# A change to a kernel

A Trainium2 kernel in raw Bass. Each change is traced through the code before it is run; then its result is given, and at the end why.

## The inputs

From the reference program:

~~~python
D_MODEL = 1024
BATCH = 1
SEQ = 512
DEPTH = 1
DEC_BATCH = 1
DEC_SEQ = 256
PAST_LEN = 128
HEAD_DIM = 64
N_HEADS_A = 8
N_HEADS_B = 8
N_KV_B = 2
WIDTH_A = N_HEADS_A * HEAD_DIM
WIDTH_B = N_HEADS_B * HEAD_DIM
KV_WIDTH_B = N_KV_B * HEAD_DIM
MIX_WIDTH = WIDTH_A + WIDTH_B
DILATED_PATTERNS = ((128, 1), (512, 4), (2048, 16))
GRID_W = 64
ROPE_THETA = 10000.0
Q_BLOCK = 128
LN_EPS = 1e-5
RMS_EPS = 1e-6
NEG_BIG = -1e30
DEEPNORM_ALPHA = (2.0 * DEPTH) ** 0.25
DEEPNORM_BETA = (8.0 * DEPTH) ** -0.25
IN_SIZES = (WIDTH_A, WIDTH_A, WIDTH_A, WIDTH_A, WIDTH_B, KV_WIDTH_B, KV_WIDTH_B, WIDTH_B)
IN_WIDTH = 4 * WIDTH_A + 2 * WIDTH_B + 2 * KV_WIDTH_B
IN_SPLITS = tuple(int(v) for v in np.cumsum(IN_SIZES)[:-1])
kernel_name = "hymba_dilated_gqa_axial_encoder"
_drawn_inputs = setup_inputs
def setup_inputs(seed: int = 0) -> dict:
    key = jax.random.key(seed)
    ks = jax.random.split(key, 8)
    x_prompt = jax.random.normal(ks[0], (BATCH, SEQ, D_MODEL), jnp.float32)
    x_sample = jax.random.normal(ks[1], (DEC_BATCH, DEC_SEQ, D_MODEL), jnp.float32)
    col_scale = np.concatenate([
        np.ones(WIDTH_A), np.ones(WIDTH_A), np.full(WIDTH_A, DEEPNORM_BETA), np.ones(WIDTH_A),
        np.ones(WIDTH_B), np.ones(KV_WIDTH_B), np.full(KV_WIDTH_B, DEEPNORM_BETA), np.ones(WIDTH_B),
    ]).astype(np.float32)
    w_in = jax.random.normal(ks[2], (DEPTH, D_MODEL, IN_WIDTH), jnp.float32) * (D_MODEL ** -0.5)
    w_in = w_in * jnp.asarray(col_scale)[None, None, :]
    w_out = jax.random.normal(ks[3], (DEPTH, MIX_WIDTH, D_MODEL), jnp.float32) * (MIX_WIDTH ** -0.5) * DEEPNORM_BETA
    q_norm = 1.0 + 0.02 * jax.random.normal(ks[4], (DEPTH, HEAD_DIM), jnp.float32)
    k_norm = 1.0 + 0.02 * jax.random.normal(ks[5], (DEPTH, HEAD_DIM), jnp.float32)
    ln_g = 1.0 + 0.02 * jax.random.normal(ks[6], (DEPTH, D_MODEL), jnp.float32)
    ln_b = 0.02 * jax.random.normal(ks[7], (DEPTH, D_MODEL), jnp.float32)
    return {"x_prompt": x_prompt, "x_sample": x_sample, "w_in": w_in, "w_out": w_out,
            "q_norm": q_norm, "k_norm": k_norm, "ln_g": ln_g, "ln_b": ln_b}
def setup_inputs(seed=0):
    import zlib
    import numpy as np
    out = dict(_drawn_inputs(seed))
    spreads = {}
    factors = {'q_norm': 27.684, 'k_norm': 22.899, 'ln_g': 7.48, 'ln_b': 7.843}
    for name, (base, spread) in spreads.items():
        noise = np.random.default_rng([zlib.crc32(name.encode()), seed]).standard_normal(out[name].shape)
        drawn = base * np.exp(spread * noise) if base else spread * noise
        out[name] = __import__('jax').numpy.asarray(drawn.astype(out[name].dtype))
    for name, factor in factors.items():
        out[name] = (out[name] * factor).astype(out[name].dtype)
    return out
~~~

## The kernel

This version passes the check below. Parts that the changes do not touch are left out, as marked.

~~~python
import math
from contextlib import ExitStack
import numpy as np
import concourse.bass as bass
from concourse import mybir
F32 = mybir.dt.float32
F32R = mybir.dt.float32r
ALU = mybir.AluOpType
ACT = mybir.ActivationFunctionType
AX = mybir.AxisListType
P = 128
D_MODEL = 1024
SEQ, DEC_SEQ = 512, 256
HEAD_DIM = 64
N_HEADS_A, N_HEADS_B, N_KV_B = 8, 8, 2
WIDTH_A, WIDTH_B, KV_WIDTH = N_HEADS_A * HEAD_DIM, N_HEADS_B * HEAD_DIM, N_KV_B * HEAD_DIM
DILATED_PATTERNS = ((128, 1), (512, 4), (2048, 16))
GRID_W = 64
# ... lines 19 to 23 left out
QT = SEQ // P
ST = DEC_SEQ // P
TILES = QT + ST
TOK = TILES * P
KT = D_MODEL // P
CW = 256
HPC = CW // HEAD_DIM
IN_WIDTH = 4 * WIDTH_A + 2 * WIDTH_B + 2 * KV_WIDTH
IN_CHUNKS, OUT_CHUNKS = IN_WIDTH // CW, D_MODEL // CW
COL = dict(qa=0, ka=WIDTH_A, va=2 * WIDTH_A, qb=3 * WIDTH_A, kb=3 * WIDTH_A + WIDTH_B,
           vb=3 * WIDTH_A + WIDTH_B + KV_WIDTH)
H_WIDTH = COL["vb"] + KV_WIDTH
CHUNKS = IN_CHUNKS + OUT_CHUNKS
ORDER = [10, 8, 11, 9, 12, 0, 2, 4, 6, 1, 3, 5, 7]
KEYS_B = 10
ALONE = 3
NORM, ROPE, VALUE, GATE = range(4)
KIND = {8: NORM, 9: NORM, 10: NORM, 11: GATE, 12: GATE, 0: ROPE, 1: ROPE, 2: ROPE, 3: ROPE,
        4: VALUE, 5: VALUE, 6: GATE, 7: GATE}
HOME = {10: COL["kb"], 8: COL["qb"], 9: COL["qb"] + CW, 11: 4, 12: 6, 0: 0, 1: CW, 2: 2 * CW, 3: 3 * CW,
# ... lines 44 to 55 stand in the diff
C_IDENT, C_MASK = 0, P
C_COSA = C_MASK + MASK_W
C_SINA = C_COSA + QT * HEAD_DIM
C_COSB = C_SINA + QT * HEAD_DIM
C_SINB = C_COSB + QT * HEAD_DIM
C_W = C_SINB + QT * HEAD_DIM
def shape_constants():
    c = np.zeros((P, C_W), np.float32)
    c[:, C_IDENT:C_IDENT + P] = np.eye(P, dtype=np.float32)
    dist = np.arange(P)[:, None] - np.arange(MASK_W)[None, :] + (QT - 1) * P
# ... lines 66 to 68 left out
    def angles(pos, dim):
# ... lines 70 to 73 left out
        return np.cos(a), np.sin(a) * sign
    pos = np.arange(SEQ)
    cos_a, sin_a = angles(pos, HEAD_DIM)
    rows, cols = angles(pos // GRID_W, HEAD_DIM // 2), angles(pos % GRID_W, HEAD_DIM // 2)
    cos_b, sin_b = (np.concatenate([r, k], -1) for r, k in zip(rows, cols))
    for at, table in ((C_COSA, cos_a), (C_SINA, sin_a), (C_COSB, cos_b), (C_SINB, sin_b)):
        c[:, at:at + QT * HEAD_DIM] = table.reshape(QT, P, HEAD_DIM).transpose(1, 0, 2).reshape(P, -1)
    return c
def head_columns(j):
    if j < N_HEADS_B:
        kv = j // (N_HEADS_B // N_KV_B)
        return (COL["qb"] + 64 * j, COL["kb"] + 64 * kv, COL["vb"] + 64 * kv,
# ... lines 86 to 91 stand in the diff
        def sb(name, shape, dt=F32):
            return ctx.enter_context(nc.sbuf_tensor(name, shape, dt))
        def sem(name):
            return ctx.enter_context(nc.semaphore(name))
        t_hi = sb("t_hi", [P, KT, TOK], F32R)
        t_lo = sb("t_lo", [P, KT, TOK], F32R)
        w_hi = sb("w_hi", [P, RING, 2, CW], F32R)
        w_lo = sb("w_lo", [P, RING, 2, CW], F32R)
        q_st = sb("q_st", [P, 2, TOK], F32R)
        k_hi = sb("k_hi", [P, 2, TOK], F32R)
# ... lines 102 to 133 stand in the diff
        bank = [ctx.enter_context(nc.psum_tensor(f"bank{i}", [P, 512], F32)) for i in range(8)]
        acc, s_ps, pt_ps, o_ps, t_ps = bank[0:2], bank[2:4], bank[4:6], bank[6], bank[7]
        x_loaded = [sem(f"x_loaded{t}") for t in range(TILES)]
        consts_loaded = sem("consts_loaded")
        norms_loaded = sem("norms_loaded")
        raw_loaded = [sem(f"raw_loaded{i}") for i in range(RAW)]
        hi_done = sem("w_hi_done")
        lo_done = sem("w_lo_done")
        tables_ready = sem("tables_ready")
        pool_consts = sem("pool_consts")
        xt_written, xt_hi, xt_lo = sem("xt_written"), sem("xt_hi"), sem("xt_lo")
        acc_ready = sem("acc_ready")
        act_evacuated, dve_evacuated = sem("act_evacuated"), sem("dve_evacuated")
        tanh_done = sem("tanh_done")
        products_ready, rope_added = sem("products_ready"), sem("rope_added")
        squared, summed, rstd_ready, normed = sem("squared"), sem("summed"), sem("rstd_ready"), sem("normed")
        pool_step, dve_step = sem("pool_step"), sem("dve_step")
        t_written, t_hi_done, t_lo_done = sem("t_written"), sem("t_hi_done"), sem("t_lo_done")
        v_split, keys_doubled = sem("v_split"), sem("keys_doubled")
# ... lines 153 to 159 stand in the diff
        xres_loaded = sem("xres_loaded")
        ln_loaded = sem("ln_loaded")
        stats_ready, ln_rstd, ln_normed, ln_scaled, y_ready = (
            sem("stats_ready"), sem("ln_rstd"), sem("ln_normed"), sem("ln_scaled"), sem("y_ready"))
        stored = sem("stored")
        block = ctx.enter_context(nc.Block())
        AHEAD = (IN_CHUNKS + 1) * SLICES + RAW
        def kind_of(c):
            return KIND[ORDER[c]] if c < IN_CHUNKS else None
        parts = [2 * (CW // P) if kind_of(c) == GATE else TILES for c in range(CHUNKS)]
        items = [(c, n) for c in range(CHUNKS) for n in range(parts[c])]
        index = {item: i for i, item in enumerate(items)}
        IN_ITEMS = index[(IN_CHUNKS, 0)]
        evac = []
        n_act = n_dve = n_rot = 0
        for c, n in items:
# ... lines 176 to 181 left out
            else:
                n_dve += 1
                evac.append((dve_evacuated, n_dve))
        gates = [item for item in items if kind_of(item[0]) == GATE]
        ropes = [item for item in items if kind_of(item[0]) in (NORM, ROPE)]
        norm_chunks = [c for c in range(IN_CHUNKS) if kind_of(c) == NORM]
        beside = [item for item in items if ALONE <= item[0] < IN_CHUNKS]
        def items_at(u):
            lo, hi = (min(len(beside), v * len(beside) // BESIDE_STEPS) for v in (u, u + 1))
            return beside[lo:hi]
        def chunk_end(list_, w_chunk):
            c = ORDER.index(w_chunk)
            return sum(1 for item in list_ if item[0] <= c)
        def copies_through(w_chunk):
            c = ORDER.index(w_chunk)
            return evac[index[(c, parts[c] - 1)]][1]
        def heads_chunk(j, what):
            if j < N_HEADS_B:
                return {"q": 8 + j // HPC, "k": KEYS_B, "v": KEYS_B}[what]
            return {"q": 0, "k": 2, "v": 4}[what] + (j - N_HEADS_B) // HPC
# ... lines 202 to 208 stand in the diff
                w, at, order = w_in, ORDER[c] * CW, list(range(KT))
            else:
                w, at, order = w_out, (c - IN_CHUNKS) * CW, split_order
            return w[:, at:at + CW].rearrange("(k p) n -> p k n", p=P), order
        def x_rows(t):
            return x_prompt[t * P:(t + 1) * P, :] if t < QT else x_sample[(t - QT) * P:(t - QT + 1) * P, :]
        def y_rows(t):
            return y_prompt[t * P:(t + 1) * P, :] if t < QT else y_sample[(t - QT) * P:(t - QT + 1) * P, :]
        own_kv = [j == 0 or head_columns(j)[4] != head_columns(j - 1)[4] for j in range(HEADS)]
# ... lines 218 to 220 left out
        for j in range(HEADS - 1):
            for n, b in enumerate(staging(j + 1)):
                steps[UNITS * j + (0, 2, 3)[n]].append(b)
# ... lines 224 to 227 left out
        staged = [t_count[staging(j)[-1]] + 1 for j in range(HEADS)]
        split_order = [*range(N_HEADS_A // 2, KT), *range(N_HEADS_A // 2)]
        split_at, step = {}, BESIDE_STEPS
        for e in split_order[:-1]:
            heads_mixed = 0 if e >= N_HEADS_A // 2 else UNITS * (N_HEADS_B + 2 * e + 2) + LAG + 1
            step = max(step, heads_mixed)
# ... lines 234 to 244 stand in the diff
        def _(sp):
            def load_slice(g):
                if g >= RAW:
                    sp.wait_ge(lo_done, g - RAW + 1)
                c, s = divmod(g, SLICES)
                source, order = chunk_source(c)
# ... lines 251 to 259 left out
            sp.wait_ge(t_written, staged[HEADS - 1])
            sp.wait_ge(v_split, HEADS // 2 + N_KV_B)
            for t in range(TILES):
                sp.dma_start(h[:, t, 0:D_MODEL], x_rows(t)).then_inc(xres_loaded, 16)
            for n, src in enumerate((ln_g, ln_b)):
                for k in range(2):
                    sp.dma_start(h[:, 2 * n + k, 2 * WIDTH_A:3 * WIDTH_A],
                                 src[None, k * 512:(k + 1) * 512].to_broadcast([P, 512])).then_inc(ln_loaded, 16)
            for g in range(AHEAD, CHUNKS * SLICES):
                load_slice(g)
            for t in range(TILES):
                for n in range(2):
                    sp.wait_ge(y_ready, 2 * t + n + 1)
                    cols = slice(n * 512, (n + 1) * 512)
                    sp.dma_start(y_rows(t)[:, cols], h[:, t, cols]).then_inc(stored, 16)
            sp.wait_ge(stored, 2 * 16 * TILES)
        @block.tensor
        def _(pe):
            def transpose_batch(dst, pieces):
                for n, src in enumerate(pieces):
                    ins = nc.tensor.transpose(dst[0:src.shape[-1], n * P:(n + 1) * P], src, ident)
                return ins
            def x_transposes(t):
                pe.wait_ge(x_loaded[t], 16)
                for b in range(2):
# ... lines 285 to 287 left out
                    transpose_batch(pt_ps[i % 2], [h[:, t, (4 * b + n) * P:(4 * b + n + 1) * P] for n in range(4)]) \
                        .then_inc(xt_written, 1)
            def project(c, n):
                i = index[(c, n)]
                if i >= 2:
                    pe.wait_ge(*evac[i - 2])
                for m, k in enumerate(chunk_source(c)[1]):
# ... lines 295 to 299 left out
                    w_h, w_l = w_hi[:, g % RING, m % 2, :], w_lo[:, g % RING, m % 2, :]
                    if kind_of(c) == GATE:
                        e, cols = n // 2, slice(0, SEQ) if n % 2 == 0 else slice(SEQ, TOK)
                        a_hi, a_lo = w_h[:, e * P:(e + 1) * P], w_l[:, e * P:(e + 1) * P]
                        b_hi, b_lo = t_hi[:, k, cols], t_lo[:, k, cols]
                        out = acc[i % 2][:, 0:cols.stop - cols.start]
                    else:
                        a_hi, a_lo = t_hi[:, k, n * P:(n + 1) * P], t_lo[:, k, n * P:(n + 1) * P]
                        b_hi, b_lo = w_h, w_l
                        out = acc[i % 2][:, 0:CW]
                    nc.tensor.matmul(out, a_lo, b_hi, start=(m == 0), stop=False)
                    nc.tensor.matmul(out, a_hi, b_lo, start=False, stop=False)
                    ins = nc.tensor.matmul(out, a_hi, b_hi, start=False, stop=(m == KT - 1))
                    if n == parts[c] - 1 and m % 2 == 1 and m < KT - 1:
                        ins.then_inc(slice_used, 1)
                ins.then_inc(acc_ready, 1)
            def t_batch(b):
# ... lines 317 to 319 left out
                qc, kc, _, _, kv, _ = head_columns(b[1])
                if b[0] == "q":
                    pe.wait_ge(rope_added, chunk_end(ropes, heads_chunk(b[1], "q")))
                    pieces = [h[:, t, qc:qc + HEAD_DIM] for t in range(QT)]
                elif b[0] == "k":
                    pe.wait_ge(keys_doubled, kv + 1)
                    pieces = [k_two[:, t, :] for t in range(QT)]
                else:
                    pieces = [h[:, QT + t, qc:qc + HEAD_DIM] for t in range(ST)]
                    if own_kv[b[1]]:
                        pieces += [k_two[:, QT + t, :] for t in range(ST)]
                transpose_batch(t_ps, pieces).then_inc(t_written, 1)
            def scores(u):
                j, k = divmod(u, UNITS)
                kv = head_columns(j)[4]
# ... lines 335 to 340 left out
                if k < QT:
                    nc.tensor.matmul(out[:], q[:, k * P:(k + 1) * P], k_lo[:, kv % 2, 0:SEQ], start=True, stop=False)
                    ins = nc.tensor.matmul(out[:], q[:, k * P:(k + 1) * P], k_hi[:, kv % 2, 0:SEQ],
                                           start=False, stop=True)
                else:
                    for t in range(ST):
                        o = out[:, t * DEC_SEQ:(t + 1) * DEC_SEQ]
                        lhs = q[:, SEQ + t * P:SEQ + (t + 1) * P]
                        nc.tensor.matmul(o, lhs, k_lo[:, kv % 2, SEQ:TOK], start=True, stop=False)
                        ins = nc.tensor.matmul(o, lhs, k_hi[:, kv % 2, SEQ:TOK], start=False, stop=True)
                ins.then_inc(s_ready, 1)
            def prob_transposes(u):
                pe.wait_ge(scaled, u + 1)
                if u >= 2:
# ... lines 355 to 380 stand in the diff
            for t in range(TILES):
                if t + 1 < TILES:
                    x_transposes(t + 1)
                pe.wait_ge(xt_lo, 2 * t + 2)
                project(0, t)
            for c in range(1, ALONE):
                for n in range(parts[c]):
                    project(c, n)
            for b in first:
                t_batch(b)
            for u in range(STEPS):
                if u < NU:
                    scores(u)
                for b in steps[u]:
# ... lines 395 to 402 stand in the diff
                for n in range(parts[c]):
                    project(c, n)
        def t_destination(b):
            j = b[1]
            kv = head_columns(j)[4]
            if b[0] == "q":
                return [(0, SEQ, q_st[0:HEAD_DIM, j % 2, 0:SEQ])]
            if b[0] == "k":
                return [(0, SEQ, k_hi[:, kv % 2, 0:SEQ])]
            out = [(0, DEC_SEQ, q_st[0:HEAD_DIM, j % 2, SEQ:TOK])]
            if own_kv[j]:
                out.append((DEC_SEQ, 2 * DEC_SEQ, k_hi[:, kv % 2, SEQ:TOK]))
            return out
        @block.scalar
        def _(act):
            act.dma_start(cst[:], consts[:, :]).then_inc(consts_loaded, 16)
            act.dma_start(norms[:, 0, :], q_norm[None, :].to_broadcast([P, HEAD_DIM])).then_inc(norms_loaded, 16)
            act.dma_start(norms[:, 1, :], k_norm[None, :].to_broadcast([P, HEAD_DIM])).then_inc(norms_loaded, 16)
            def weights_high(g):
                act.wait_ge(raw_loaded[g % RAW], 16 * (g // RAW + 1))
                if g >= RING:
                    c, s = divmod(g - RING, SLICES)
                    if s < SLICES - 1:
                        act.wait_ge(slice_used, (SLICES - 1) * c + s + 1)
                    else:
                        act.wait_ge(acc_ready, index[(c, parts[c] - 1)] + 1)
                nc.scalar.activation(w_hi[:, g % RING, :, :], raw[:, g % RAW, :, :], ACT.Copy).then_inc(hi_done, 1)
            def x_high(t):
                for b in range(2):
                    i = 2 * t + b
                    act.wait_ge(xt_written, i + 1)
                    nc.scalar.activation(t_hi[:, 4 * b:4 * b + 4, t * P:(t + 1) * P],
                                         pt_ps[i % 2][:].rearrange("p (n q) -> p n q", n=4), ACT.Copy) \
                        .then_inc(xt_hi, 1)
            def evacuate(c, n):
                i = index[(c, n)]
                kind = kind_of(c)
                if kind == ROPE:
                    return
                act.wait_ge(acc_ready, i + 1)
# ... lines 443 to 453 stand in the diff
                    nc.scalar.activation(h[:, n, at:at + CW], acc[i % 2][:, 0:CW], ACT.Copy).then_inc(act_evacuated, 1)
            def t_high(b):
                n = t_count[b]
                act.wait_ge(t_written, n + 1)
                if b[0] in ("q", "k"):
                    j = b[1]
                    if j >= 2:
                        act.wait_ge(s_ready, UNITS * (j - 1))
                for a, z, dst in t_destination(b):
                    ins = nc.scalar.activation(dst, t_ps[0:dst.shape[0], a:z], ACT.Copy)
                ins.then_inc(t_hi_done, 1)
            def exps(u):
                j, k = divmod(u, UNITS)
                act.wait_ge(s_masked, u + 1)
                rows = [(k, 0, SEQ)] if k < QT else [(QT + t, t * DEC_SEQ, (t + 1) * DEC_SEQ) for t in range(ST)]
                for t, a, z in rows:
                    s = prob[:, u % PRING, a:z]
                    ins = nc.scalar.activation(s, s, ACT.Exp, scale=-1.0, bias=nmax[:, j, t:t + 1],
                                               accum_out=den[:, j, t:t + 1])
# ... lines 473 to 481 stand in the diff
                    act.wait_ge(acc_ready, IN_ITEMS)
                j = 2 * e - N_HEADS_A if e >= N_HEADS_A // 2 else 2 * e + N_HEADS_B
                act.wait_ge(mixed, mixed_through(j + 1))
                nc.scalar.activation(t_hi[:, e, :], mix_t[:, e, :], ACT.Copy).then_inc(mix_hi, 1)
            for g in range(2):
                weights_high(g)
# ... lines 488 to 496 left out
            for c in range(1, ALONE):
                for n in range(parts[c]):
# ... lines 499 to 501 left out
            for b in first:
                t_high(b)
            for u in range(STEPS):
                for b in steps[u]:
                    t_high(b)
                if LAG <= u < NU + LAG:
# ... lines 508 to 513 stand in the diff
                    evacuate(c, n)
                if u in split_at:
                    split_mixed(split_order.index(split_at[u]))
            split_mixed(KT - 1)
            for g in range((IN_CHUNKS + 1) * SLICES, CHUNKS * SLICES):
                weights_high(g)
            for t in range(TILES):
                act.wait_ge(ln_rstd, t + 1)
                r = h[:, t, 0:D_MODEL]
                nc.scalar.activation(r, r, ACT.Identity, scale=lnr[:, t, 0:1], bias=lnr[:, t, 1:2]) \
                    .then_inc(ln_normed, 1)
        @block.vector
        def _(dve):
            links = [0]
            def after(ins):
                links[0] += 1
                ins.then_inc(dve_step, 1)
                dve.wait_ge(dve_step, links[0])
            def swap_halves(out, in_, tab, heads, block_w):
                n = HEAD_DIM // block_w
                w = block_w // 2
                for a, b in ((0, w), (w, 0)):
                    for k in range(n):
                        o = out.rearrange("p (m d) -> p m d", d=HEAD_DIM)[:, :, k * block_w + a:k * block_w + a + w]
                        i = in_.rearrange("p (m d) -> p m d", d=HEAD_DIM)[:, :, k * block_w + b:k * block_w + b + w]
                        tt = tab[:, None, k * block_w + a:k * block_w + a + w].to_broadcast([P, heads, w])
                        ins = nc.vector.tensor_tensor(o, i, tt, ALU.mult)
                return ins
            def heads_of(ap):
                return ap.rearrange("p (m d) -> p m d", d=HEAD_DIM)
            def x_low(t):
                for b in range(2):
                    i = 2 * t + b
                    dve.wait_ge(xt_hi, i + 1)
                    at = t_hi[:, 4 * b:4 * b + 4, t * P:(t + 1) * P]
                    nc.vector.tensor_tensor(t_lo[:, 4 * b:4 * b + 4, t * P:(t + 1) * P],
                                            pt_ps[i % 2][:].rearrange("p (n q) -> p n q", n=4),
                                            at.bitcast(F32), ALU.subtract).then_inc(xt_lo, 1)
            def rotate(src, cos, sin, heads, block_w, n):
                if n >= 2:
                    dve.wait_ge(rope_added, n - 1)
                nc.vector.tensor_tensor(heads_of(tmp_c[:, n % 2, 0:heads * HEAD_DIM]), heads_of(src),
                                        cos[:, None, :].to_broadcast([P, heads, HEAD_DIM]), ALU.mult)
                ins = swap_halves(tmp_s[:, n % 2, 0:heads * HEAD_DIM], src, sin, heads, block_w)
                ins.then_inc(products_ready, 1)
            def sums(c, t):
                i = norm_chunks.index(c)
                n = i * TILES + t
                dve.wait_ge(squared, n + 1)
                m = norm_heads(c)
# ... lines 564 to 570 stand in the diff
                at = HOME[ORDER[c]]
                src = h[:, t, at:at + m * HEAD_DIM]
                k = t if t < QT else t - QT
# ... lines 574 to 580 stand in the diff
                    m = gates.index((c, n))
                    cols = slice(0, SEQ) if n % 2 == 0 else slice(SEQ, TOK)
# ... lines 583 to 589 stand in the diff
                    rotate(acc[i % 2][:, 0:CW], table(C_COSA, n), table(C_SINA, n), HPC, HEAD_DIM,
                           ropes.index((c, n)))
            def mask_max(u):
                j, k = divmod(u, UNITS)
                is_a = head_columns(j)[5]
                dve.wait_ge(s_ready, u + 1)
                if u >= PRING:
                    dve.wait_ge(pt_ready, u - PRING + 1)
                rows = [(k, 0, SEQ)] if k < QT else [(QT + t, t * DEC_SEQ, (t + 1) * DEC_SEQ) for t in range(ST)]
                for t, a, z in rows:
                    if is_a:
                        m0 = C_MASK + (QT - 1 - (t if t < QT else t - QT)) * P
                        mask = cst[:, m0:m0 + z - a]
                    else:
                        mask = zero[:].to_broadcast([P, z - a])
                    ins = nc.vector.tensor_tensor_reduce(
                        out=prob[:, u % PRING, a:z], in0=s_ps[u % 2][:, a:z], in1=mask, scale=-SCALE,
                        scalar=-NEG_BIG, op0=ALU.add, op1=ALU.min, accum_out=nmax[:, j, t:t + 1])
# ... lines 608 to 614 stand in the diff
                dve.wait_ge(t_hi_done, n + 1)
                for a, z, dst in t_destination(b):
                    if b[0] == "k" or a:
                        kv = head_columns(b[1])[4]
                        lo = k_lo[:, kv % 2, 0:SEQ] if b[0] == "k" else k_lo[:, kv % 2, SEQ:TOK]
                        ins = nc.vector.tensor_tensor(lo, t_ps[:, a:z], dst.bitcast(F32), ALU.subtract)
                    else:
                        low = q_st[HEAD_DIM:P, b[1] % 2, 0:SEQ] if b[0] == "q" else \
                            q_st[HEAD_DIM:P, b[1] % 2, SEQ:TOK]
                        ins = nc.vector.tensor_tensor(low, t_ps[0:HEAD_DIM, a:z], dst.bitcast(F32), ALU.subtract)
                ins.then_inc(t_lo_done, 1)
            def invert(u):
                j, k = divmod(u, UNITS)
# ... lines 628 to 657 stand in the diff
                sums(0, t - 1)
            sums(0, TILES - 1)
            def after_projection(c, n):
                if kind_of(c) == NORM:
                    sums(c, n)
                if kind_of(c - 1) == NORM:
                    for t in late_tiles(c, n):
                        norm_and_rotate(c - 1, t)
                evacuate(c, n)
            for c in range(1, ALONE):
                for n in range(parts[c]):
# ... lines 669 to 671 left out
            for u in range(STEPS):
                if 1 <= u < NU + 1:
                    invert(u - 1)
                if u < NU:
                    mask_max(u)
                for b in steps[u]:
# ... lines 678 to 685 stand in the diff
            dve.wait_ge(mix_hi, KT)
            dve.wait_ge(mix_lo, KT - 1)
            nc.vector.tensor_tensor(t_lo[:, e, :], mix_t[:, e, :], t_hi[:, e, :].bitcast(F32), ALU.subtract) \
                .then_inc(mix_lo, 1)
            def residual(c, t):
                i = index[(IN_CHUNKS + c, t)]
                r = h[:, t, c * CW:(c + 1) * CW]
                dve.wait_ge(acc_ready, i + 1)
                after(nc.vector.scalar_tensor_tensor(out=r, in0=r, scalar=ALPHA, in1=acc[i % 2][:, 0:CW],
                                                     op0=ALU.mult, op1=ALU.add))
                nc.vector.bn_stats(stats[:, t, c, :], r).then_inc(dve_evacuated, 1)
                if c == OUT_CHUNKS - 1:
                    dve.wait_ge(*evac[i])
                    nc.vector.bn_aggr(mv[:, t, :], stats[:, t, :, :]).then_inc(stats_ready, 1)
            def affine(t):
                dve.wait_ge(ln_normed, t + 1)
                r = h[:, t, 0:512]
                after(nc.vector.tensor_tensor(r, r, h[:, 0, 2 * WIDTH_A:3 * WIDTH_A], ALU.mult))
                nc.vector.tensor_tensor(r, r, h[:, 2, 2 * WIDTH_A:3 * WIDTH_A], ALU.add).then_inc(y_ready, 1)
                dve.wait_ge(ln_scaled, t + 1)
                r = h[:, t, 512:D_MODEL]
                nc.vector.tensor_tensor(r, r, h[:, 3, 2 * WIDTH_A:3 * WIDTH_A], ALU.add).then_inc(y_ready, 1)
            dve.wait_ge(xres_loaded, 16 * TILES)
            dve.wait_ge(ln_loaded, 64)
            for c in range(OUT_CHUNKS):
                for t in range(TILES):
                    residual(c, t)
                    if c == OUT_CHUNKS - 1 and t >= 2:
# ... lines 714 to 717 left out
        def _(pool):
            links = [0]
            def after(ins):
                links[0] += 1
                ins.then_inc(pool_step, 1)
                pool.wait_ge(pool_step, links[0])
            def inverse_root(out, v, y, power):
                after(nc.gpsimd.tensor_tensor(y, v, power, ALU.pow))
                return newton(out, v, y)
            def newton(out, v, y):
                after(nc.gpsimd.tensor_tensor(out, y, y, ALU.mult))
                after(nc.gpsimd.tensor_tensor(out, out, v, ALU.mult))
                after(nc.gpsimd.tensor_scalar(out, out, -0.5, 1.5, ALU.mult, ALU.add))
                return nc.gpsimd.tensor_tensor(out, out, y, ALU.mult)
            def weights_low(g):
                pool.wait_ge(hi_done, g + 1)
                nc.gpsimd.tensor_tensor(w_lo[:, g % RING, :, :], raw[:, g % RAW, :, :],
                                        w_hi[:, g % RING, :, :].bitcast(F32), ALU.subtract).then_inc(lo_done, 1)
            def square(c, t):
# ... lines 737 to 743 stand in the diff
                if n >= 2:
                    pool.wait_ge(summed, n - 1)
                at = HOME[ORDER[c]]
                src = h[:, t, at:at + m * HEAD_DIM]
                nc.gpsimd.tensor_tensor(squares[:, n % 2, 0:m * HEAD_DIM], src, src, ALU.mult).then_inc(squared, 1)
            def head_views(c, t):
                i, m = norm_chunks.index(c), norm_heads(c)
                flat = slice(t * HPC, t * HPC + m)
                return ssq[:, i % 2, t, 0:m], rstd[:, i % 2, flat], scr[:, flat], half[:, 0:m]
            def head_power(c, t):
                i = norm_chunks.index(c)
                pool.wait_ge(summed, i * TILES + t + 1)
                v, _, y, power = head_views(c, t)
                after(nc.gpsimd.tensor_scalar(v, v, 1.0 / HEAD_DIM, RMS_EPS, ALU.mult, ALU.add))
                after(nc.gpsimd.tensor_tensor(y, v, power, ALU.pow))
            def head_rstd(c):
                i, m = norm_chunks.index(c), norm_heads(c)
# ... lines 761 to 764 left out
            def add_rotation(c, t):
                n = ropes.index((c, t))
                m = norm_heads(c)
                pool.wait_ge(products_ready, n + 1)
                if ORDER[c] in (0, 1, 2, 3):
                    pool.wait_ge(xt_written, 2 * TILES)
                at = HOME[ORDER[c]]
                nc.gpsimd.tensor_tensor(h[:, t, at:at + m * HEAD_DIM], tmp_c[:, n % 2, 0:m * HEAD_DIM],
                                        tmp_s[:, n % 2, 0:m * HEAD_DIM], ALU.add).then_inc(rope_added, 1)
            def split_values(j):
# ... lines 775 to 781 stand in the diff
                after(nc.gpsimd.tensor_scalar(hi, src, 1.0, 0.0, ALU.mult, ALU.add))
                nc.gpsimd.tensor_tensor(v_st[:, kv % 2, :, HEAD_DIM:2 * HEAD_DIM], src, hi.bitcast(F32),
                                        ALU.subtract).then_inc(v_split, 1)
            def double_keys(j):
                kc, kv, is_a = head_columns(j)[1], *head_columns(j)[4:6]
                pool.wait_ge(rope_added, chunk_end(ropes, heads_chunk(j, "k")))
                if kv:
# ... lines 789 to 791 left out
                nc.gpsimd.tensor_scalar(out, h[:, :, None, kc:kc + HEAD_DIM].to_broadcast([P, TILES, 2, HEAD_DIM]),
                                        1.0, 0.0, ALU.mult, ALU.add).then_inc(keys_doubled, 1)
            def scale(u):
                j, k = divmod(u, UNITS)
                pool.wait_ge(den_inverted, u + 1)
                rows = [(k, 0, SEQ)] if k < QT else [(QT + t, t * DEC_SEQ, (t + 1) * DEC_SEQ) for t in range(ST)]
                for t, a, z in rows:
                    s = prob[:, u % PRING, a:z]
                    ins = nc.gpsimd.tensor_scalar(s, s, den[:, j, t:t + 1], 0.5, ALU.mult, ALU.mult)
                ins.then_inc(scaled, 1)
            def mixed_low(n):
                e = split_order[n]
                pool.wait_ge(mix_hi, n + 1)
                nc.gpsimd.tensor_tensor(t_lo[:, e, :], mix_t[:, e, :], t_hi[:, e, :].bitcast(F32), ALU.subtract) \
# ... lines 806 to 832 left out
            for c in range(1, ALONE):
                for n in range(parts[c]):
# ... lines 835 to 837 left out
            for u in range(STEPS):
                j, k = divmod(u, UNITS)
                if 1 <= u < NU + 1:
                    scale(u - 1)
                if j + 1 < HEADS and own_kv[j + 1] and k == 0:
                    double_keys(j + 1)
                if j + 1 < HEADS and own_kv[j + 1] and k == 4:
# ... lines 845 to 847 left out
                if u in split_at:
                    mixed_low(split_order.index(split_at[u]))
            for g in range((IN_CHUNKS + 1) * SLICES, CHUNKS * SLICES):
                weights_low(g)
            def scale_second_half(t):
                pool.wait_ge(ln_normed, t + 1)
                r = h[:, t, 512:D_MODEL]
                nc.gpsimd.tensor_tensor(r, r, h[:, 1, 2 * WIDTH_A:3 * WIDTH_A], ALU.mult).then_inc(ln_scaled, 1)
            pool.wait_ge(ln_loaded, 64)
            for t in range(TILES):
                pool.wait_ge(stats_ready, t + 1)
                v, m = mv[:, t, 1:2], mv[:, t, 0:1]
                after(nc.gpsimd.tensor_scalar(lnr[:, t, 2:3], v, 1.0, LN_EPS, ALU.mult, ALU.add))
                after(inverse_root(lnr[:, t, 0:1], lnr[:, t, 2:3], lnr[:, t, 3:4], half[:, 0:1]))
                after(nc.gpsimd.tensor_tensor(lnr[:, t, 1:2], lnr[:, t, 0:1], m, ALU.mult))
                nc.gpsimd.tensor_scalar(lnr[:, t, 1:2], lnr[:, t, 1:2], -1.0, 0.0, ALU.mult, ALU.add) \
# ... lines 864 to 867 left out
def kernel(**inputs):
# ... lines 869 to 883 left out
    args += [nc.dram_tensor(n, (s, D_MODEL), F32, kind="ExternalOutput").ap()
             for n, s in (("y_prompt", SEQ), ("y_sample", DEC_SEQ))]
    build(nc, *args)
    r = run_bass_kernel_spmd(nc, [arrays], core_ids=[0])
    return (r.results[0]["y_prompt"].reshape(1, SEQ, D_MODEL), r.results[0]["y_sample"].reshape(1, DEC_SEQ, D_MODEL))
~~~

## The check

Each version is built for the chip and then run in the instruction-level simulator with its race detector on. The run must end, and the outputs must be finite and agree with the reference within bounds. A version can fail by a data race, a semaphore race, a deadlock, NaN or inf, wrong values, a read of memory that it has not written, or a refusal by the build. The simulator fills memory that was never written with NaN and refuses most reads of bytes that still belong to an earlier tile.

## Change 1, to the kernel above

~~~diff
--- before.py
+++ after.py
@@ -44,12 +44,13 @@
         4: 4 * CW, 5: 5 * CW, 6: 0, 7: 2}
 SLICES = KT // 2
 RAW = 2
-RING = 7
+RING = 6
 HEADS = N_HEADS_B + N_HEADS_A
 UNITS = QT + 1
 NU = HEADS * UNITS
-PRING = 4
-LAG = 3
+GROUPS = QT // 2 + 1
+PRING = 3
+LAG = 2
 STEPS = NU + LAG + 1
 BESIDE_STEPS = 62
 MASK_W = (QT - 1) * P + SEQ
@@ -86,6 +87,8 @@
                 (WIDTH_A + 64 * j) // P, kv, False)
     h = j - N_HEADS_B
     return (COL["qa"] + 64 * h, COL["ka"] + 64 * h, COL["va"] + 64 * h, 64 * h // P, N_KV_B + h, True)
+def head_rows(j):
+    return slice(HEAD_DIM * (j % 2), HEAD_DIM * (j % 2 + 1))
 def build(nc, x_prompt, x_sample, w_in, w_out, q_norm, k_norm, ln_g, ln_b, consts, y_prompt, y_sample):
     ctx = ExitStack()
     with ctx:
@@ -102,32 +105,35 @@
         k_lo = sb("k_lo", [P, 2, TOK], F32R)
         v_st = sb("v_st", [P, 2, TILES, 2 * HEAD_DIM], F32R)
         k_two = sb("k_two", [P, TILES, 2 * HEAD_DIM])
-        p_hi = sb("p_hi", [P, 2, SEQ], F32R)
-        p_lo = sb("p_lo", [P, 2, SEQ], F32R)
+        p_hi = sb("p_hi", [P, 2, 2, SEQ], F32R)
+        p_lo = sb("p_lo", [P, 2, 2, SEQ], F32R)
         h = sb("h", [P, TILES, H_WIDTH])
         mix_t = sb("mix_t", [P, KT, TOK])
         raw = sb("raw", [P, RAW, 2, CW])
         cst = sb("cst", [P, C_W])
-        cosg = sb("cosg", [P, 2, QT, HEAD_DIM])
-        sing = sb("sing", [P, 2, QT, HEAD_DIM])
+        cos_k = sb("cos_k", [P, QT, HEAD_DIM])
+        sin_k = sb("sin_k", [P, QT, HEAD_DIM])
         tmp_c = sb("tmp_c", [P, 2, CW])
         tmp_s = sb("tmp_s", [P, 2, CW])
         prob = sb("prob", [P, PRING, SEQ])
-        tanh = sb("tanh", [P, 2, SEQ])
+        tanh = sb("tanh", [P, SEQ])
+        o_lo = sb("o_lo", [P, SEQ])
         nmax = sb("nmax", [P, HEADS, TILES])
         den = sb("den", [P, HEADS, TILES])
         norms = prob[:, 0, 0:2 * HEAD_DIM].rearrange("p (w d) -> p w d", w=2)
         ssq = sb("ssq", [P, 2, TILES, HPC])
-        squares = tanh[:, :, 0:CW]
+        squares = tanh[:].rearrange("p (n c) -> p n c", c=CW)
         rstd = sb("rstd", [P, 2, TILES * HPC])
-        stats = sing[:, 0].rearrange("p t d -> p (t d)")[:, 0:TILES * OUT_CHUNKS * 6] \
-            .rearrange("p (t c s) -> p t c s", c=OUT_CHUNKS, s=6)
         mv = sb("mv", [P, TILES, 2])
         lnr = sb("lnr", [P, TILES, 4])
         half = sb("half", [P, TILES * HPC])
         zero = sb("zero", [P, 1])
         scr = sb("scr", [P, TILES * HPC])
         ident = cst[:, C_IDENT:C_IDENT + P]
+        cos_b = cst[:, C_COSB:C_COSB + QT * HEAD_DIM].rearrange("p (t d) -> p t d", d=HEAD_DIM)
+        sin_b = cst[:, C_SINB:C_SINB + QT * HEAD_DIM].rearrange("p (t d) -> p t d", d=HEAD_DIM)
+        stats = cst[:, C_COSB:C_COSB + TILES * OUT_CHUNKS * 6] \
+            .rearrange("p (t c s) -> p t c s", c=OUT_CHUNKS, s=6)
         def table(at, t):
             k = t if t < QT else t - QT
             return cst[:, at + k * HEAD_DIM:at + (k + 1) * HEAD_DIM]
@@ -153,7 +159,7 @@
         s_ready, s_masked = sem("s_ready"), sem("s_masked")
         exp_done = sem("exp_done")
         pt_ready, pt_hi_done, pt_lo_done = sem("pt_ready"), sem("pt_hi_done"), sem("pt_lo_done")
-        pv_done = sem("pv_done")
+        pv_done, low_copied = sem("pv_done"), sem("low_copied")
         den_inverted, scaled, mixed = sem("den_inverted"), sem("scaled"), sem("mixed")
         mix_hi, mix_lo = sem("mix_hi"), sem("mix_lo")
         slice_used = sem("slice_used")
@@ -202,7 +208,7 @@
         def late_tiles(c, n):
             return range(n * TILES // parts[c], (n + 1) * TILES // parts[c])
         def slices_at(c, n):
-            at = {1: [0], 2: [1], 3: [2], 5: [3]} if parts[c] == TILES else {0: [0], 1: [1], 2: [2], 3: [3]}
+            at = {1: [0], 3: [1], 5: [2, 3]} if parts[c] == TILES else {0: [0], 2: [1], 3: [2, 3]}
             return [(c + 1) * SLICES + s for s in at.get(n, [])]
         def chunk_source(c):
             if c < IN_CHUNKS:
@@ -234,11 +240,16 @@
             split_at[step] = e
             step += 2
         assert max(split_at) < STEPS
-        def mixes_at(u):
-            j, k = divmod(u - LAG - 1, UNITS)
-            return [(j, k - QT + 1)] if 0 <= j < HEADS and k >= QT - 1 else []
+        def group_of(u):
+            j, k = divmod(u, UNITS)
+            return GROUPS * j + k // 2
+        def groups_at(u):
+            v = u - LAG - 1
+            return [group_of(v)] if 0 <= v < NU and (v == NU - 1 or group_of(v + 1) != group_of(v)) else []
         def mixed_through(j):
-            return 2 * (j + 1)
+            return GROUPS * (j + 1)
+        def transposed_at(u):
+            return group_of(u) % 2, u % UNITS % 2
         def norm_heads(c):
             return N_KV_B if ORDER[c] == KEYS_B else HPC
         @block.sync
@@ -355,26 +366,29 @@
                     pe.wait_ge(pt_lo_done, u - 1)
                 transpose_batch(pt_ps[u % 2], [prob[:, u % PRING, n * P:(n + 1) * P] for n in range(4)]) \
                     .then_inc(pt_ready, 1)
-            def values(u):
-                j, k = divmod(u, UNITS)
+            def values(g):
+                j, k = divmod(g, GROUPS)
                 kv = head_columns(j)[4]
                 if k == 0:
                     pe.wait_ge(v_split, kv + 1)
-                    if j:
-                        pe.wait_ge(mixed, mixed_through(j - 1))
-                if k == QT:
-                    pe.wait_ge(mixed, mixed_through(j) - 1)
-                pe.wait_ge(pt_lo_done, u + 1)
-                groups = [(k, 0, QT, 0)] if k < QT else [(t, QT, ST, t * ST) for t in range(ST)]
-                for t, base, keys, piece in groups:
-                    o = o_ps[0:HEAD_DIM, t * P:(t + 1) * P]
-                    for n in range(keys):
-                        cols = slice((piece + n) * P, (piece + n + 1) * P)
-                        vh = v_st[:, kv % 2, base + n, 0:HEAD_DIM]
-                        vl = v_st[:, kv % 2, base + n, HEAD_DIM:2 * HEAD_DIM]
-                        nc.tensor.matmul(o, vh, p_lo[:, u % 2, cols], start=(n == 0), stop=False)
-                        nc.tensor.matmul(o, vl, p_hi[:, u % 2, cols], start=False, stop=False)
-                        ins = nc.tensor.matmul(o, vh, p_hi[:, u % 2, cols], start=False, stop=(n == keys - 1))
+                if g >= 2:
+                    pe.wait_ge(mixed, g - 1)
+                u = UNITS * j + 2 * k
+                sample = k == GROUPS - 1
+                pe.wait_ge(pt_lo_done, u + (1 if sample else 2))
+                base, keys = (QT, ST) if sample else (0, QT)
+                o = o_ps[:, g % 2 * 2 * P:(g % 2 + 1) * 2 * P].rearrange("p (t q) -> p t q", t=2)
+                for n in range(keys):
+                    if sample:
+                        hi, lo = (a[:, g % 2, 0, :].rearrange("p (t n q) -> p t n q", n=ST, q=P)[:, :, n, :]
+                                  for a in (p_hi, p_lo))
+                    else:
+                        hi, lo = (a[:, g % 2, :, n * P:(n + 1) * P] for a in (p_hi, p_lo))
+                    v = v_st[:, kv % 2, base + n, :]
+                    passes = [(o, v, hi), (o[0:HEAD_DIM], v[:, 0:HEAD_DIM], lo)]
+                    last = n == keys - 1
+                    for out, lhs, rhs in passes[::-1] if last else passes:
+                        ins = nc.tensor.matmul(out, lhs, rhs, start=(n == 0 and rhs is hi), stop=(last and rhs is hi))
                 ins.then_inc(pv_done, 1)
             pe.wait_ge(consts_loaded, 16)
             x_transposes(0)
@@ -395,8 +409,8 @@
                     t_batch(b)
                 if LAG <= u < NU + LAG:
                     prob_transposes(u - LAG)
-                if u > LAG:
-                    values(u - LAG - 1)
+                for g in groups_at(u):
+                    values(g)
                 for item in items_at(u):
                     project(*item)
             for c in range(IN_CHUNKS, CHUNKS):
@@ -443,11 +457,11 @@
                 if kind == GATE:
                     m = gates.index((c, n))
                     w = SEQ if n % 2 == 0 else DEC_SEQ
-                    if m >= 2:
-                        act.wait_ge(dve_evacuated, m - 1)
-                    if n < 2:
+                    if m >= 1:
+                        act.wait_ge(dve_evacuated, m)
+                    if n == 0:
                         act.wait_ge(summed, TILES * sum(1 for d in norm_chunks if d < c))
-                    nc.scalar.activation(tanh[:, m % 2, 0:w], acc[i % 2][:, 0:w], ACT.Tanh, scale=0.5) \
+                    nc.scalar.activation(tanh[:, 0:w], acc[i % 2][:, 0:w], ACT.Tanh, scale=0.5) \
                         .then_inc(tanh_done, 1)
                 else:
                     at = HOME[ORDER[c]]
@@ -473,9 +487,15 @@
                 ins.then_inc(exp_done, 1)
             def prob_high(u):
                 act.wait_ge(pt_ready, u + 1)
-                if u >= 2:
-                    act.wait_ge(pv_done, u - 1)
-                nc.scalar.activation(p_hi[:, u % 2, :], pt_ps[u % 2][:], ACT.Copy).then_inc(pt_hi_done, 1)
+                if group_of(u) >= 2:
+                    act.wait_ge(pv_done, group_of(u) - 1)
+                slot, place = transposed_at(u)
+                nc.scalar.activation(p_hi[:, slot, place, :], pt_ps[u % 2][:], ACT.Copy).then_inc(pt_hi_done, 1)
+            def copy_low(g):
+                act.wait_ge(pv_done, g + 1)
+                rows = head_rows(g // GROUPS)
+                cols = slice(g % 2 * 2 * P, (g % 2 + 1) * 2 * P)
+                nc.scalar.activation(o_lo[rows, cols], o_ps[HEAD_DIM:P, cols], ACT.Copy).then_inc(low_copied, 1)
             def split_mixed(n):
                 e = split_order[n]
                 if n == 0:
@@ -508,6 +528,8 @@
                     prob_high(u - LAG)
                 if u < NU:
                     exps(u)
+                for g in groups_at(u):
+                    copy_low(g)
                 for c, n in items_at(u):
                     for g in slices_at(c, n):
                         weights_high(g)
@@ -564,7 +586,7 @@
                 nc.vector.reduce_sum(ssq[:, i % 2, t, 0:m], heads_of(squares[:, n % 2, 0:m * HEAD_DIM]), axis=AX.X) \
                     .then_inc(summed, 1)
             def norm_and_rotate(c, t):
-                which = 1 if ORDER[c] == KEYS_B else 0
+                cos, sin = (cos_k, sin_k) if ORDER[c] == KEYS_B else (cos_b, sin_b)
                 m = norm_heads(c)
                 i = norm_chunks.index(c)
                 dve.wait_ge(rstd_ready, i + 1)
@@ -574,7 +596,7 @@
                 r = rstd[:, i % 2, t * HPC:t * HPC + m]
                 after(nc.vector.tensor_tensor(heads_of(src), heads_of(src),
                                               r[:, :, None].to_broadcast([P, m, HEAD_DIM]), ALU.mult))
-                rotate(src, cosg[:, which, k, :], sing[:, which, k, :], m, HEAD_DIM // 2, ropes.index((c, t)))
+                rotate(src, cos[:, k, :], sin[:, k, :], m, HEAD_DIM // 2, ropes.index((c, t)))
             def evacuate(c, n):
                 i = index[(c, n)]
                 if kind_of(c) == GATE:
@@ -583,7 +605,7 @@
                     w = cols.stop - cols.start
                     dve.wait_ge(tanh_done, m + 1)
                     nc.vector.scalar_tensor_tensor(
-                        out=mix_t[:, HOME[ORDER[c]] + n // 2, cols], in0=tanh[:, m % 2, 0:w], scalar=1.0,
+                        out=mix_t[:, HOME[ORDER[c]] + n // 2, cols], in0=tanh[:, 0:w], scalar=1.0,
                         in1=acc[i % 2][:, 0:w], op0=ALU.add, op1=ALU.mult).then_inc(dve_evacuated, 1)
                 elif kind_of(c) == ROPE:
                     dve.wait_ge(acc_ready, i + 1)
@@ -608,7 +630,8 @@
                 ins.then_inc(s_masked, 1)
             def prob_low(u):
                 dve.wait_ge(pt_hi_done, u + 1)
-                nc.vector.tensor_tensor(p_lo[:, u % 2, :], pt_ps[u % 2][:], p_hi[:, u % 2, :].bitcast(F32),
+                slot, place = transposed_at(u)
+                nc.vector.tensor_tensor(p_lo[:, slot, place, :], pt_ps[u % 2][:], p_hi[:, slot, place, :].bitcast(F32),
                                         ALU.subtract).then_inc(pt_lo_done, 1)
             def t_low(b):
                 n = t_count[b]
@@ -628,30 +651,29 @@
                 t = slice(k, k + 1) if k < QT else slice(QT, TILES)
                 dve.wait_ge(exp_done, u + 1)
                 nc.vector.reciprocal(den[:, j, t], den[:, j, t]).then_inc(den_inverted, 1)
-            def mix(j, part):
-                e = head_columns(j)[3]
-                rows = slice(HEAD_DIM * (j % 2), HEAD_DIM * (j % 2) + HEAD_DIM)
-                cols = slice(0, SEQ) if part == 0 else slice(SEQ, TOK)
-                dve.wait_ge(pv_done, UNITS * j + QT + part)
-                g = mix_t[rows, e, cols]
-                nc.vector.tensor_tensor(g, o_ps[0:HEAD_DIM, 0:cols.stop - cols.start], g, ALU.mult).then_inc(mixed, 1)
+            def mix(g):
+                j, k = divmod(g, GROUPS)
+                rows = head_rows(j)
+                cols = slice(g % 2 * 2 * P, (g % 2 + 1) * 2 * P)
+                dve.wait_ge(low_copied, g + 1)
+                o = o_lo[rows, cols]
+                after(nc.vector.tensor_tensor(o, o_ps[0:HEAD_DIM, cols], o, ALU.add))
+                gate = mix_t[rows, head_columns(j)[3], 2 * P * k:2 * P * (k + 1)]
+                nc.vector.tensor_tensor(gate, o, gate, ALU.mult).then_inc(mixed, 1)
             nc.vector.memset(zero[:], 0.0)
             nc.vector.memset(half[:], -0.5).then_inc(pool_consts, 1)
             dve.wait_ge(consts_loaded, 16)
             dve.wait_ge(norms_loaded, 32)
-            for w in range(2):
+            for w, cos, sin in ((1, cos_k[:], sin_k[:]), (0, cos_b, sin_b)):
                 g = norms[:, w, :]
-                nc.vector.tensor_tensor(cosg[:, w], cst[:, C_COSB:C_COSB + QT * HEAD_DIM]
-                                        .rearrange("p (t d) -> p t d", d=HEAD_DIM),
-                                        g[:, None, :].to_broadcast([P, QT, HEAD_DIM]), ALU.mult)
-                sin = cst[:, C_SINB:C_SINB + QT * HEAD_DIM].rearrange("p (t d) -> p t d", d=HEAD_DIM)
+                nc.vector.tensor_tensor(cos, cos_b, g[:, None, :].to_broadcast([P, QT, HEAD_DIM]), ALU.mult)
                 q = HEAD_DIM // 4
                 for k in range(4):
                     o = k ^ 1
-                    nc.vector.tensor_tensor(sing[:, w, :, k * q:(k + 1) * q], sin[:, :, k * q:(k + 1) * q],
+                    nc.vector.tensor_tensor(sin[:, :, k * q:(k + 1) * q], sin_b[:, :, k * q:(k + 1) * q],
                                             g[:, None, o * q:(o + 1) * q].to_broadcast([P, QT, q]), ALU.mult) \
                         .then_inc(tables_ready, 1)
-            dve.wait_ge(tables_ready, 8)
+                dve.wait_ge(tables_ready, 4 if w else 8)
             x_low(0)
             for t in range(1, TILES):
                 x_low(t)
@@ -678,8 +700,8 @@
                     t_low(b)
                 if LAG <= u < NU + LAG:
                     prob_low(u - LAG)
-                for m in mixes_at(u):
-                    mix(*m)
+                for g in groups_at(u):
+                    mix(g)
                 for item in items_at(u):
                     after_projection(*item)
             e = split_order[-1]
@@ -737,7 +759,7 @@
                 n = norm_chunks.index(c) * TILES + t
                 m = norm_heads(c)
                 pool.wait_ge(*evac[index[(c, t)]])
-                if t < 2:
+                if t == 0:
                     before = sum(1 for g in gates if g[0] < c)
                     if before:
                         pool.wait_ge(dve_evacuated, before)
@@ -775,7 +797,7 @@
                 _, _, vc, _, kv, is_a = head_columns(j)
                 pool.wait_ge(act_evacuated, copies_through(heads_chunk(j, "v")))
                 if kv >= 2:
-                    pool.wait_ge(pv_done, UNITS * (N_HEADS_B // N_KV_B * (kv - 1) if kv <= N_KV_B else
+                    pool.wait_ge(pv_done, GROUPS * (N_HEADS_B // N_KV_B * (kv - 1) if kv <= N_KV_B else
                                                    N_HEADS_B + kv - 1 - N_KV_B))
                 hi = v_st[:, kv % 2, :, 0:HEAD_DIM]
                 src = h[:, :, vc:vc + HEAD_DIM]
~~~

### Trace

1. The hunks, in order.
 - RING 7→6, PRING 4→3, LAG 3→2, and new GROUPS = 4//2+1 = 3. STEPS becomes 80+2+1 = 83.
 - `head_rows` selects partitions 0-63 or 64-127.
 - Buffers: `p_hi`/`p_lo` become [P,2,2,512], `cosg`/`sing` become `cos_k`/`sin_k`, `tanh` becomes single, `o_lo` is new, and `squares` and `stats` move.
 - Semaphore `low_copied` is new.
 - `slices_at` is rescheduled.
 - `group_of`, `groups_at` and `transposed_at` replace `mixes_at`, and `mixed_through` changes its count.
 - PE `values(g)` writes halves of `o_ps` (bank 6) on all 128 partitions.
 - ACT: gate waits, `prob_high`, and new `copy_low`, which reads `o_ps` rows 64-127.
 - DVE: tables, `prob_low`, and `mix(g)`, which reads `o_ps` rows 0-63.
 - Pool: `square` and `split_values` waits.

2. Space. Per partition, `w_hi` and `w_lo` lose 2 KiB each and `p_hi` and `p_lo` gain 4 KiB each. The tables lose 2 KiB, `prob` loses 2, `tanh` loses 2, and `o_lo` adds 2. The net is zero.

3. Weight ring. With RING 6, slice s of chunk c+1 takes the place of g-6 = 4c+s-2. For s=0 and 1 that is chunk c-1, finished. For s=2 and 3 it is slices 0 and 1 of chunk c, which ACT awaits at the last part (n=5, or n=3 for a gate). PE raises `slice_used` at m=1 and m=3 of that part, needing `evac[i-2]`, already issued by ACT or DVE. There is no cycle in the printed lines; the prologue loads are left out.

4. Tables. `cos_k` and `sin_k` are built first from `cos_b` and `sin_b`; `dve.wait_ge(tables_ready, 4 if w else 8)` then precedes the in-place scaling. Each in-place operation uses identical input and output patterns. `stats` needs 6*4*6 = 144 columns of the 256 at C_COSB, and is written by DVE after DVE's last rotation there, which DVE's later waits on `rope_added` cover. This closes.

5. `tanh` and `squares`. Gate m waits for `dve_evacuated` ≥ m, so the single buffer is free. `square` at t == 0 waits for earlier gates, and a gate with n == 0 waits for the sums; later parts follow in queue order on the same engine. This closes.

6. `prob` ring of 3. `mask_max(u)` waits for `pt_ready` ≥ u-2, meaning unit u-3 was transposed, at PE step u-1. `scores(u)` comes later on PE. No cycle results.

7. `p_hi`/`p_lo` and the arithmetic.
 - Units 0,1 go to places 0,1 of slot g%2; units 2,3 likewise; unit 4 goes to place 0.
 - `values` waits for `pt_lo_done` ≥ u+2, or u+1 for the sample. For head 0 these are 2, 4 and 5.
 - `prob_high` waits for `pv_done` ≥ group-1 before reuse, and `prob_low` follows it through `pt_hi_done`.
 - The sample rearrangement t,n,q matches transpose piece 2t+n.
 - The first hi pass starts all 128 rows, and the lo pass adds to rows 0-63. Within one group no second start occurs, so the sums are right.
 - The gate columns are 0-255, 256-511 and 512-767.

8. `o_lo` reuse. `copy_low(g)` follows `pv_done` of g, and `values(g)` waited for `mixed` ≥ g-1, so `mix(g-2)` has finished with that half. The add and the multiply are separated by `after`. `split_values` counts 12 groups for kv=2 and 24 for kv=3, matching 4 and 8 heads. All of this closes.

9. Bank 6 between PE and its readers. `values(g)` writes half g%2 on four quadrants after `pe.wait_ge(mixed, g - 1)`, which covers `mix(g-2)` only. Could `copy_low(g-1)` and `mix(g-1)` still be reading the other half of the same bank? The Trainium skill's PSUM page says that two engines on one bank and quadrant at once raise `PSUM_COLLISION` even at disjoint columns. An indirect order has to be sought.

10. Groups with k=0 or 1. Let v' be the last unit of g-1. Then g ends at v'+2, and `prob_low(v'+2)` runs at DVE step v'+4. `mix(g-1)` runs at step v'+3, and its `after` makes DVE wait for the `o_ps` read. So `pt_lo_done` implies that read is over; `copy_low(g-1)` came before it through `low_copied`. These two cases are ordered.

11. The sample group, k=2. It ends at v'+1. `prob_low(v'+1)` runs at DVE step v'+3, and within that step it precedes `for g in groups_at(u): mix(g)`. Head 0: v'=3, g=2. At DVE step 6 the order is `prob_low(4)`, then `mix(1)`. PE runs `values(1)` at step 6 and `values(2)` at step 7. `values(2)` waits for `mixed` ≥ 1, satisfied by `mix(0)`, and for `pt_lo_done` ≥ 5, satisfied before `mix(1)`.

12. Does something else on PE between them wait past `mix(1)`?
 - `prob_transposes(5)` at step 7 waits for `scaled` ≥ 6, from `invert(5)` at the start of DVE step 6, before `mix(1)`. Its `pt_lo_done` ≥ 4 is also earlier.
 - `scores(7)` has left-out waits. DVE's `mask_max(7)` needs its own result, so the latest mask it can await is `mask_max(6)`, before `mix(1)` in step 6.
 - The beside list has 54 items over 62 steps, so at most one per step. The projection at step 6 awaits the evacuation two items back, from an earlier step; step 7 has no projection.
 - A staged batch at step 7 can await t_low work of step 5.
 - `invert(6)`, the first DVE work after step 6, feeds `prob_transposes(6)` at PE step 8.
 None of these orders `mix(1)` or `copy_low(1)` before `values(2)`.

13. The overlap. ACT's `copy_low(1)` reads partitions 64-127 and DVE's `mix(1)` reads 0-63 of columns 256-511 of bank 6. PE's `values(2)` writes columns 0-255 on partitions 0-127. Quadrants are shared with both readers. The old code had `if k == QT: pe.wait_ge(mixed, mixed_through(j) - 1)` before the sample writes, and a full wait at k == 0. The removed waits kept that bank exclusive. The same gap recurs for every head.

14. Forecast: arithmetic, rings and step order hold, but the sample group's matmuls are unordered with the reads of the preceding group in the same PSUM bank. Byte-wise the halves are disjoint, so the failure depends on bank-level checking, which the cited rule supports. A PSUM bank conflict is the expected first failure.

Verdict before the run: it fails with a data race (chance of passing: 30 in 100).

### Result

The version failed with a data race.

~~~text
PsumBankConflict: PSUM bank conflict (core 0): PE WRITE(bank6) and the earlier Activation READ(bank6) both use PSUM bank 6, partitions 64-95, and nothing orders them: the earlier instruction is Activation instruction #76 and engine PE is only synchronized with Activation instructions through #74.
Prior Instruction I-4309 : ACT Activation wait:S[pv_done]>=2 out=[dt.float32@o_lo_set+256:[[512, 64], [1, 256]]] in=[dt.float32@bank6_set+33024:[[512, 64], [1, 256]], 0, 1, 0] func=ActivationFunctionType.Copy  update:S[low_copied]++1
Current Instruction I-981 :  PE Matmult wait:S[pt_lo_done]>=5 out=[dt.float32@bank6_set:[[512, 128], [1, 256]]] in=[dt.float32r@p_hi_set:[[2048, 128], [256, 2], [1, 128]], dt.float32r@v_st_set+512:[[1536, 128], [1, 128]]] start_tensor_calc=True stop_tensor_calc=False tile_size=(128, 128) tile_position=(0, 0) 
~~~

## Trying a fix

Steps 9 to 13 found this: PE's `values(2)` (I-981, `pt_lo_done` at 5) writes bank 6 against ACT's `copy_low(1)` (I-4309, instruction #76, `pv_done` at 2), partitions 64-95. PE is ordered only through #74. `values(g)` must wait for `mix(g-1)`, which follows `copy_low(g-1)`.

~~~diff
--- before.py
+++ after.py
@@ -372,6 +372,6 @@
                 if k == 0:
                     pe.wait_ge(v_split, kv + 1)
-                if g >= 2:
-                    pe.wait_ge(mixed, g - 1)
+                if g:
+                    pe.wait_ge(mixed, g)
                 u = UNITS * j + 2 * k
                 sample = k == GROUPS - 1
~~~

`mixed` at g orders both reads of group g-1, ACT's through `low_copied` and DVE's own, before any write of `values(g)`. The new risk is a deadlock. `mix(g-1)` stands at a lower step than `values(g)`, and the DVE work before it needs PE work of that step or earlier, so no cycle appears. Sizes and counts are unchanged. What remains is a second fault hidden by the first, most likely in the weight ring's left-out prologue lines. Chance of passing: 85 in 100.

The patched version passed the check.

The pass confirms that the wait closes the reported conflict and that no other fault stops the check. It does not show which other heads were exposed, and the patched version was not run on a chip. The patch cures the fault: both reads of group g-1 end before the write. It gives up filling one half while the other is read, and it also holds PE through the gate multiply, which reads no PSUM. The forecast's guess of a second fault in left-out prologue lines was not borne out.

## Why change 1 failed

The rule comes from the Trainium skill's PSUM page: two engines may not use one PSUM bank in the same quadrant at once, even at disjoint columns. In the kernel before the change, waits on `mixed` at `k == 0` and `k == QT` kept PE off the bank until it had been read.

A chip is at risk too: the Trainium skill reports `PSUM_COLLISION` and wrong reads for a TensorE write overlapping a ScalarE read, disjoint columns included. Whether these two overlap in time there is not run.

The trace in hindsight. The forecast was right, and by the real cause. Steps 11 to 13 decided it, and they hold.

Step 12 rested partly on left-out lines: the waits of `scores(7)` and of the staged batch were bounded, not read. The message bears out its conclusion for `copy_low(1)`. Step 13's "The same gap recurs for every head" was not run, as the check stopped at head 0.

The result settles step 14's doubt whether the check works by bank; it does. Step 3 left the prologue loads open; the patched version's pass shows no fault there, nor a second one elsewhere.

To carry over. When a change splits one PSUM bank into column halves so that TensorE fills one while ScalarE or VectorE reads the other, check that no write can overlap a read of that bank in a shared quadrant, whichever columns each takes. An order that comes through other waits is enough. Test every group type, since a shorter last group can lose an order that the longer groups get indirectly.
